# A change to a kernel

A Trainium2 kernel in raw Bass. Each change is traced through the code before it is run; then its result is given, and at the end why.

## The inputs

From the reference program:

~~~python
D_MODEL = 1024
BATCH = 1
SEQ = 512
DEPTH = 2
ATT_HEADS = 8
ATT_HEAD_DIM = 64
ATT_WIDTH = ATT_HEADS * ATT_HEAD_DIM
DILATED_PATTERNS = ((128, 1), (512, 4), (2048, 16))
ATT_BLOCK = 128
ROPE_THETA = 500000.0
ROPE_DIM = ATT_HEAD_DIM // 4
MLSTM_HEADS = 4
MLSTM_HEAD_DIM = 128
MLSTM_WIDTH = MLSTM_HEADS * MLSTM_HEAD_DIM
MLSTM_CHUNK = 64
CONV_WIDTH = 4
FORGET_BIAS = 3.0
D_FF = 4 * D_MODEL
NORM_EPS = 1e-6
COL_AQ = 0
COL_AK = COL_AQ + ATT_WIDTH
COL_AV = COL_AK + ATT_WIDTH
COL_MQ = COL_AV + ATT_WIDTH
COL_MK = COL_MQ + MLSTM_WIDTH
COL_MV = COL_MK + MLSTM_WIDTH
COL_MO = COL_MV + MLSTM_WIDTH
COL_MI = COL_MO + MLSTM_WIDTH
COL_MF = COL_MI + MLSTM_HEADS
COL_GA = COL_MF + MLSTM_HEADS
COL_GB = COL_GA + D_MODEL
D_IN = COL_GB + D_MODEL
DEPTH_2 = 1
SSD_HEADS = 16
SSD_HEAD_DIM = 64
SSD_INNER = SSD_HEADS * SSD_HEAD_DIM
SSD_GROUPS = 2
SSD_STATE = 128
SSD_CONV_DIM = SSD_INNER + 2 * SSD_GROUPS * SSD_STATE
SSD_CHUNK = 128
ATT_KV_HEADS = 2
IDX_HEADS = 4
def setup_inputs(seed=0):
    out = dict(first_inputs(seed))
    for name, value in second_inputs(seed + 1).items():
        if name != "x":
            out[name + "_2"] = value
    return out
def setup_inputs(seed=0):
    import zlib
    import numpy as np
    out = dict(_drawn_inputs(seed))
    spreads = {}
    factors = {'conv_b': 3.061}
    for name, (base, spread) in spreads.items():
        noise = np.random.default_rng([zlib.crc32(name.encode()), seed]).standard_normal(out[name].shape)
        drawn = base * np.exp(spread * noise) if base else spread * noise
        out[name] = jnp.asarray(drawn.astype(out[name].dtype))
    for name, factor in factors.items():
        out[name] = (out[name] * factor).astype(out[name].dtype)
    return out
~~~

## The kernel

This version passes the check below. Parts that the changes do not touch are left out, as marked.

~~~python
import math
from contextlib import ExitStack
import numpy as np
import concourse.bass as bass
from concourse import mybir
F32 = mybir.dt.float32
F32R = mybir.dt.float32r
I32 = mybir.dt.int32
ACT = mybir.ActivationFunctionType
ALU = mybir.AluOpType
AX = mybir.AxisListType
P = 128
T = 512
TT = T // P
D = 1024
KD = D // P
DEPTH = 2
EPS = 1e-6
BIG = 1e30
SLOT = 2048
UC = SLOT // KD
UT = UC // P
ARENA = 25728
HEADS, HD = 8, 64
MH, MD = 4, 128
CONV = 4
DFF = 4 * D
AQ, AK, AV, MQ, MK, MV, MO = (512 * i for i in range(7))
# ... lines 29 to 33 left out
ROPE_THETA, ROPE_DIM = 500000.0, HD // 4
# ... lines 35 to 46 left out
FF2 = 2816
TOPK = 128
# ... lines 49 to 55 stand in the diff
C_END = C_CNT + len(WINDOWS) * 16
def up32(n):
    return (n + 31) // 32 * 32
def constants():
    c = np.zeros((P, C_END), np.float32)
# ... lines 61 to 73 stand in the diff
    for b in range(TT):
        dist = i[:, None] - i[None, :] + (TT - 1 - b) * P
        n = sum(((dist >= 0) & (dist % dil == 0) & (dist <= win)).astype(int) for win, dil in PATTERNS)
# ... lines 77 to 83 stand in the diff
        c[:, C_CNT + 16 * g:C_CNT + 16 * (g + 1)] = 1.0 / np.minimum(np.arange(1, 17), w)
    return c
class Stage:
    side, begin, budget = None, 0, 0
    def __init__(self, k, name, prev):
        self.k, self.name, self.prev, self.ends = k, name, prev, []
        self.base = dict(k.tallies.get(name, {}))
    def beside(self, side, begin, budget):
        self.side, self.begin, self.budget = side, begin, budget
# ... lines 93 to 95 left out
    def side_pe(self, pe, n, steps):
        if self.side:
            self.side.emit_pe(pe, self.share(n + 1, steps))
    def side_out(self, who, eng, n, steps):
        if self.side:
            self.side.emit_out(who, eng, self.share(n, steps))
    def sem(self, name):
        key = f"{self.name}_{name}"
        if key not in self.k.named:
            self.k.named[key] = self.k.new_sem(key)
        return self.k.named[key]
    def at(self, name, n):
        return self.sem(name), n + self.base.get(name, 0)
    def tally(self):
        return {}
    def settle(self):
        total = self.k.tallies.setdefault(self.name, {})
        for name, n in self.tally().items():
            total[name] = total.get(name, 0) + n
    def join(self, eng):
        for p in self.prev:
            for s, v in p.ends:
                eng.wait_ge(s, v)
    def sp(self, e): pass
# ... lines 120 to 122 left out
class Kern:
    def __init__(self, nc, ctx):
        self.nc, self.ctx, self.named, self.tallies, self.tiles = nc, ctx, {}, {}, {}
        self.top = (nc.sbuf_base + 31) // 32 * 32
    def new_sem(self, name):
        return self.ctx.enter_context(self.nc.semaphore(name))
    def at(self, name, off, cols, dt=F32, parts=P):
        assert off + cols <= self.arena_words, (name, off, cols)
        key = name, off, cols, dt, parts
        if key not in self.tiles:
            same = sum(1 for known in self.tiles if known[0] == name)
            self.tiles[key] = self.nc.alloc_sbuf_tensor_at(f"{name}_{same}" if same else name, [parts, cols], dt,
                                                           offset=self.arena + 4 * off)
        return self.tiles[key]
# ... lines 137 to 142 left out
    def const(self, c):
        return self.cst[:, c:c + P]
    def col(self, c):
        return self.pall[:, c:c + 1]
# ... lines 147 to 168 left out
def load_unit(k, sp, u0, du, src, cols):
    slot = k.slot(u0)
    if not (isinstance(du, int) and u0 + du < 2):
        sp.wait_ge(k.split, du * CHUNKS + (u0 - 1) * CHUNKS)
    n = src.shape[1]
    dst = k.wraw[:, slot * SLOT:slot * SLOT + n * cols].rearrange("p (k n) -> p k n", n=cols)
# ... lines 175 to 248 left out
class Hand(Stage):
    ACC, SUMS, RSTD = 5, 6, 7
    def __init__(self, k, prev, tile, w, at, rstd, seed=KD - 1):
        super().__init__(k, "hand", prev)
        self.tile, self.w, self.rstd, self.seed = tile, w, rstd, seed
        self.order = [t for t in range(KD) if t != seed]
        self.sq = [k.at(f"hand_square{t}", at + t * T, T)[:, :] for t in range(KD)]
        self.acc = self.sq[seed]
        self.diag = self.sq[self.order[1]]
        self.ahead = None
        self.ends = [self.at("rstd", 1), self.at("recip", 1)]
# ... lines 260 to 266 left out
        act.activation(self.k.hh(t), self.x(t), ACT.Copy, scale=self.w(t)).then_inc(self.sem("hi"), 1)
# ... lines 268 to 275 left out
    def add(self, dve, n):
        t, ps = self.order[n], self.k.ps[:, self.ACC, :]
        dve.wait_ge(*self.at("squared", max(t, self.seed) + 1))
        if n:
            dve.wait_ge(*self.at("added", n))
        out = self.acc if n == KD - 2 else ps
        dve.tensor_tensor(out, ps, self.sq[t], ALU.add).then_inc(self.sem("added"), 1)
# ... lines 283 to 305 left out
    def act(self, act):
# ... lines 307 to 311 left out
        act.activation(k.root[:, 0:TT], k.ps[:, self.SUMS, 0:TT], ACT.Sqrt, bias=k.eps[:, 0:1],
                       scale=1.0 / D).then_inc(self.sem("root"), 1)
# ... lines 314 to 325 left out
class TwoNorms(Hand):
    FIRST, ACC2 = 5, 4
    def __init__(self, k, prev, tile, w, w1, w1sq, at, rstd):
        super().__init__(k, prev, tile, w, at, rstd)
        self.w1, self.w1sq = w1, w1sq
        self.acc2, self.diag2 = self.sq[self.order[0]], self.sq[self.order[2]]
        self.r1, self.r2 = k.stat[:, 0:TT], k.stat[:, TT:2 * TT]
        self.m2, self.root2 = k.stat[:, 2 * TT:3 * TT], k.stat[:, 3 * TT:4 * TT]
# ... lines 334 to 336 left out
        t, ps = self.order[n], self.k.ps[:, self.ACC2, :]
# ... lines 338 to 362 left out
    def act(self, act):
# ... lines 364 to 368 left out
        act.activation(k.root[:, 0:TT], k.ps[:, self.SUMS, 0:TT], ACT.Sqrt, bias=k.eps[:, 0:1],
                       scale=1.0 / D).then_inc(self.sem("root"), 1)
        act.wait_ge(*self.at("first", 3))
        act.activation(self.root2, self.m2, ACT.Sqrt, bias=k.eps[:, 0:1], scale=1.0 / D)\
# ... lines 373 to 391 left out
    def __init__(self, k, hand):
        super().__init__(k, "first_norm", [])
        self.hand = hand
        self.ends = [hand.at("normed", KD)]
# ... lines 396 to 402 left out
class LastNorm(Hand):
    SUMS, SLOTS = 7, 3
    def __init__(self, k, prev, tile, w, at):
        super(Hand, self).__init__(k, "hand", prev)
        self.tile, self.w = tile, w
        self.sq = [k.at(f"last_square{t}", at + t * T, T)[:, :] for t in range(self.SLOTS)]
        self.acc = k.at("last_sum", at + self.SLOTS * T, T)[:, :]
        self.ends = [self.at("recip", 1)]
    def tile_act(self, act, t):
# ... lines 412 to 416 left out
        act.activation(self.x(t), self.x(t), ACT.Copy, scale=self.w(t)).then_inc(self.sem("hi"), 1)
# ... lines 418 to 422 left out
    def add(self, dve, t):
        dve.wait_ge(*self.at("squared", t + 1))
        if t > 1:
            dve.wait_ge(*self.at("added", t - 1))
        dve.tensor_tensor(self.acc, self.acc, self.sq[(t - 1) % self.SLOTS], ALU.add).then_inc(self.sem("added"), 1)
    def act(self, act):
        k = self.k
        act.activation(k.eps[:, 4:5], k.eps[:, 0:1], ACT.Sqrt)
        act.wait_ge(*self.at("sums", 1))
# ... lines 432 to 439 stand in the diff
        super().__init__(k, name, prev)
        self.units, self.jobs, self.pieces = [], [], []
        self.pos = {"pe": 0, "act": 0, "dve": 0}
        self.joined = set()
        self.early = self.posts = 0
        self.hand, self.before, self.hooks = hand, before, {}
# ... lines 446 to 448 left out
    def unit(self, src, kt, cols, xh, xl, jobs):
# ... lines 450 to 454 left out
        for job in jobs:
            job.n, job.u, job.kt, job.cols, job.xh, job.xl = len(self.jobs), u, kt, cols, xh, xl
            job.last, job.lead, job.chunked = job is jobs[-1], lead, short and job is jobs[0]
            if job.n < 4:
                job.need = [*job.need, self.before.tile(job.n)]
# ... lines 460 to 481 left out
    def ends_at(self, upto=None):
        n = sum(1 for job in self.jobs if upto is None or job.end <= upto)
        ends = [self.at(f"bank{b}", (n + 3 - b) // 4) for b in range(min(4, n))]
        return ends + [self.posted(self.jobs[n - 1])] if self.jobs[n - 1].posts else ends
    def read(self, job):
        return self.at(f"bank{job.n % 4}", job.n // 4 + 1)
    def posted(self, job):
        return self.at("post", job.posts)
    def sp(self, sp):
# ... lines 491 to 494 left out
        if who not in self.joined:
            self.joined.add(who)
            self.join(eng)
    def done(self, eng, job):
        if job.last:
            eng.wait_ge(self.k.unit_used, job.u + 1)
        else:
            eng.wait_ge(*self.at("job", job.early))
    def lead_pe(self, pe, jobs):
        k = self.k
        for job in jobs:
# ... lines 506 to 508 left out
                [k.unit_used if job.last else self.sem("job") for job in jobs])
# ... lines 510 to 520 left out
    def step_pe(self, pe, job, t, i):
# ... lines 522 to 524 left out
        if job.chunked and t in (None, t0) and i and parts(i, job.cols) > parts(i - 1, job.cols):
# ... lines 526 to 538 left out
        else:
            _, t1, off, width, pitch = job.tm
# ... lines 541 to 550 left out
            mm.then_inc(k.unit_used if job.last else self.sem("job"), 1)
    def emit_out(self, who, eng, upto):
        while self.pos[who] < len(self.jobs) and self.jobs[self.pos[who]].end <= upto:
# ... lines 554 to 556 left out
            if job.who == who:
                self.done(eng, job)
                job.evac(eng, job.n % 4).then_inc(self.sem(f"bank{job.n % 4}"), 1)
            if who == "act":
                if job.last and not job.lead and job.u + 2 < self.k.units:
                    hi_unit(self.k, eng, job.u + 2, 0)
# ... lines 563 to 568 stand in the diff
        self.jobs, self.upto = jobs, upto or len(jobs.pieces)
        self.ends = [e for p in prev for e in p.ends] + jobs.ends_at(ends or upto)
    def pe(self, pe):
        self.jobs.emit_pe(pe, self.upto)
    def act(self, act):
        self.jobs.emit_out("act", act, self.upto)
# ... lines 575 to 615 stand in the diff
        self.q, self.kk, self.v, self.mask, self.yhi, self.ylo, self.bias = q, kk, v, mask, yhi, ylo, bias
        self.ns = k.at(f"{name}_negscores", ns, 2 * T)
# ... lines 618 to 622 left out
        self.ends = [self.at("lo", self.pairs)]
        self.steps = 3 * (self.N + 3)
    PROBS, TURNED, ROW = TT * (TT + 1) // 2 * P, 13 * P, 3 * P
# ... lines 626 to 636 left out
    def pe(self, pe):
        k = self.k
        self.join(pe)
        for n in range(self.N + 3):
# ... lines 641 to 663 left out
            if 0 <= m < self.N:
                for j in range(2):
# ... lines 666 to 671 left out
                    tr.then_inc(self.sem("turned"), 1)
# ... lines 673 to 706 left out
    def act(self, act):
        k = self.k
        self.join(act)
        for n in range(self.N + 3):
# ... lines 711 to 728 left out
            if 0 <= m < self.N:
                p, i = divmod(m, TT)
                for j in range(2):
# ... lines 732 to 735 left out
                    dst = self.pt[:, a:a + (i + 1) * self.ROW].rearrange("p (b q) -> p b q", q=self.ROW)
# ... lines 737 to 739 left out
class Conv(Stage):
    def __init__(self, k, name, prev, src, dst, tiles, wcol, bcol, jobs, ahead):
        super().__init__(k, name, prev)
        self.src, self.dst, self.tiles, self.wcol, self.bcol = src, dst, tiles, wcol, bcol
        self.jobs, self.ahead = jobs, 2 * ahead
        self.ends = [self.at("silu", tiles)]
# ... lines 746 to 751 left out
        job = self.jobs[t]
        return self.side.posted(job) if job.post else self.side.read(job)
    def act(self, act):
        k = self.k
        self.join(act)
        for p in range(0, self.tiles + self.ahead, 2):
            if p < self.tiles:
                self.side.emit_out("act", act, self.jobs[p + 1].end)
            for t in range(p, min(p + 2, self.tiles)):
                act.wait_ge(*self.ready(t))
                act.activation(self.dst[:, t * T:(t + 1) * T], self.tap(t, 0), ACT.Identity,
                               bias=k.col(self.bcol + t), scale=k.col(self.wcol + t))\
# ... lines 764 to 792 left out
    def __init__(self, k, name, prev, tmp, out, w, pre, also=None):
        super().__init__(k, name, prev)
        self.also = also
        self.tmp, self.out, self.w, self.pre = tmp, out, w, pre
        self.ends = [self.at("step", 11)]
# ... lines 798 to 839 left out
    def __init__(self, k, name, prev, rows, p0, n, out):
        super().__init__(k, name, prev)
        self.rows, self.p0, self.n, self.out = rows, p0, n, out
        self.ends = [self.at("cols", 1)]
# ... lines 844 to 851 left out
        tr.then_inc(self.sem("turned"), 1)
# ... lines 853 to 857 left out
    def __init__(self, k, name, prev, sp, g8):
        super().__init__(k, name, prev)
        self.spf, self.g8 = sp, g8
        self.ends = [self.at("emt", 1)]
# ... lines 862 to 869 left out
        tr.then_inc(self.sem("rows"), 1)
# ... lines 871 to 907 left out
        act.activation(k.acol[:, 16:32], k.ps[:, 7, 0:16], ACT.Exp).then_inc(self.sem("emt"), 1)
# ... lines 909 to 914 left out
        self.conv = conv
        self.qk, self.v, self.mo, self.yhi, self.ylo, self.ncol = qk, v, mo, yhi, ylo, ncol
# ... lines 917 to 923 left out
        self.ends = [self.at("lo", MH), self.at("hi", MH)]
# ... lines 925 to 983 left out
        st = k.stat
# ... lines 985 to 1092 left out
    def __init__(self, k, name, hand, before, g, merged):
        super().__init__(k, name, [hand], hand, before)
        self.g, self.merged, self.gated, self.rstd = g, merged, 0, hand.rstd
        self.users = [None] * 4
        self.final = {}
    def tally(self):
        return {**super().tally(), "gated": self.gated}
    def gate(self, wgate, half, bias=None, free=()):
        k = self.k
        self.gates = []
# ... lines 1103 to 1118 left out
    def up(self, wup, kt, y, half, add, need=(), free=()):
# ... lines 1120 to 1145 left out
    def __init__(self, k, name, prev, x, hi, lo, upto, tile, part=None):
        super().__init__(k, name, prev)
        self.x, self.hi, self.lo, self.upto, self.tile = x, hi, lo, upto, tile
        self.t0 = part.upto if part else 0
        if part:
            self.base = part.base
        self.ends = [self.at("lo", upto)]
# ... lines 1153 to 1169 left out
    def __init__(self, k, name, prev, w, x, xh, xl, read):
        super().__init__(k, name, prev)
        self.read = read
        self.w, self.x, self.xh, self.xl = w, x, xh, xl
        self.u0 = units(k, 4)
        self.ends = [self.at("added", 8)]
# ... lines 1176 to 1223 left out
    def __init__(self, k, prev, hand, lead, free, src, n, fhi, flo, scr):
        super().__init__(k, "up", prev)
        self.rstd, self.lead, self.free = hand.rstd, hand if lead else None, free
        self.src, self.n, self.fhi, self.flo = src, n, fhi, flo
        self.r = scr[0]
        self.f = scr[1]
        self.u0 = units(k, n)
        self.ends = [self.at("lo", n), self.at("hi", n)]
        self.banks = [self.at("r", n)]
# ... lines 1233 to 1303 left out
    def __init__(self, k, name, hand, free, src, n, fhi, flo, scr):
        super().__init__(k, name, [hand])
        self.lead, self.rstd, self.free = hand, hand.rstd, free
        self.src, self.n, self.fhi, self.flo = src, n, fhi, flo
        self.r, self.f = scr[0][:, :], scr[1][:, :]
        self.u0 = units(k, 2 * n)
        self.ends = [self.at("lo", n), self.at("hi", n)]
        self.banks = [self.at("a", n), self.at("b", n)]
# ... lines 1312 to 1373 left out
class Down(Stage):
    hand = None
    def __init__(self, k, name, prev, up, src, n, fhi, flo):
        super().__init__(k, name, prev)
        self.up = up
        self.src, self.n, self.fhi, self.flo = src, n, fhi, flo
        self.u0 = units(k, n)
        self.ends = [self.at("added", 8)]
# ... lines 1382 to 1385 left out
    def sp(self, sp):
# ... lines 1387 to 1454 left out
class Params(Stage):
    def __init__(self, k, name, sets, norm, at):
        super().__init__(k, name, [])
        self.sets, self.norm = sets, norm
        self.prow = [k.at(f"{name}_rows{i}", at + i * P, P) for i in range(len(sets))]
        self.nrow = k.at(f"{name}_norm", at + len(sets) * P, P)
        self.ends = [self.at("cols", 1 + len(sets) + 2 + DEPTH)]
    def turn_norm(self, pe):
        k = self.k
        pe.transpose(k.ps[:, 7, 0:KD], self.nrow[0:KD, :], k.const(C_ID)[0:KD, 0:KD])\
          .then_inc(self.sem("turned"), 1)
    def norm_dve(self, dve):
        k = self.k
        dve.wait_ge(*self.at("turned", 1))
        dve.tensor_copy(k.first[:, :], k.ps[:, 7, 0:KD]).then_inc(self.sem("cols"), 1)
    def turn(self, pe):
        k = self.k
        pe.wait_ge(*self.at("landed", 16 * sum(len(rows) for rows, _ in self.sets)))
# ... lines 1473 to 1475 left out
        tr.then_inc(self.sem("turned"), 1)
    def dve(self, dve):
        k = self.k
        dve.wait_ge(*self.at("turned", 2))
        for i, (_, dst) in enumerate(self.sets):
            dve.tensor_copy(dst, k.ps[:, 7, i * P:i * P + NPC]).then_inc(self.sem("cols"), 1)
        dve.wait_ge(*self.at("cols", 1 + len(self.sets)))
# ... lines 1483 to 1486 left out
        for l in range(DEPTH):
            a = l * NPC + B1 + 24
            dve.tensor_scalar(k.hbias[:, l * 20:l * 20 + 20], k.pall[:, a:a + 20], 0.5, None, ALU.mult)\
               .then_inc(self.sem("cols"), 1)
class Loads(Stage):
    def __init__(self, k, name, prev, params, angles, table, units):
        super().__init__(k, name, prev)
# ... lines 1494 to 1507 stand in the diff
        self.bcasts = bcasts
        self.ends = [self.at("landed", 16 * len(bcasts))]
    def tally(self):
        return {"landed": 16 * len(self.bcasts)}
    def act(self, act):
        for dst, src in self.bcasts:
            act.dma_start(dst, src).then_inc(self.sem("landed"), 16)
class Fill(Stage):
    def __init__(self, k, name, prev, fills):
        super().__init__(k, name, prev)
        self.fills = fills
        self.ends = [self.at("filled", len(fills))]
# ... lines 1520 to 1525 left out
class Setup(Stage):
    def __init__(self, k, name, prev, x, params, loads):
        super().__init__(k, name, prev)
        self.x, self.params, self.loads = x, params, loads
        self.xtm = k.at("setup_x", 0, TT * D)
        self.ends = [loads.at("table", 16)]
    def tile(self, t):
        return self.at("fm_dve" if t % 2 else "fm_act", t // 2 + 1)
    def pe(self, pe):
        k = self.k
        pe.wait_ge(*self.loads.at("identity", 32))
        self.params.turn_norm(pe)
        for t in range(TT):
            pe.wait_ge(*self.at(f"x{t}", 16))
            for c in range(KD):
                if t == 0 and c == KD - 1:
                    pe.wait_ge(*self.params.at("cols", 1))
                tr = pe.transpose(k.ps[:, c, t * P:(t + 1) * P],
                                  self.xtm[:, t * D + c * P:t * D + (c + 1) * P], k.const(C_ID))
                if t == TT - 1:
                    tr.then_inc(self.sem("turned"), 1)
    def act(self, act):
# ... lines 1548 to 1552 left out
        act.wait_ge(*self.params.at("cols", 1))
        for c in range(0, KD, 2):
            act.wait_ge(*self.at("turned", c + 1))
# ... lines 1556 to 1559 left out
        for t in range(KD):
            self.hand.square(act, t)
        self.hand.ahead = 2
# ... lines 1563 to 1568 stand in the diff
            dve.tensor_copy(k.xT[:, c * T:(c + 1) * T], k.ps[:, c, :]).then_inc(self.sem("fm_dve"), 1)
        dve.wait_ge(*self.params.at("cols", 1))
        for t in range(4):
            self.hand.lo(dve, t)
        self.hand.last_dve(dve)
class Angles(Stage):
# ... lines 1575 to 1582 stand in the diff
        sp.dma_start(self.posi[:, :], self.positions.broadcast_to([P, T])).then_inc(self.sem("pos"), 16)
    def dve(self, dve):
# ... lines 1585 to 1608 left out
class Rotary(Stage):
    def __init__(self, k, name, prev, angles):
        super().__init__(k, name, prev)
        self.rs, self.rc = angles.w[2], angles.w[3]
        self.ends = [self.at("cos", 1)]
    def act(self, act):
        k = self.k
        self.join(act)
        act.activation(k.sin[:, :], self.rs[:, :], ACT.Sin).then_inc(self.sem("sines"), 1)
        act.activation(k.cos[:, :], self.rc[:, :], ACT.Sin).then_inc(self.sem("sines"), 1)
    def dve(self, dve):
        k = self.k
        dve.wait_ge(*self.at("sines", 2))
        dve.tensor_scalar(k.cos[:, :], k.cos[:, :], k.cst[:, C_MSK:C_MSK + 1], k.cst[:, C_UNM:C_UNM + 1],
                          ALU.mult, ALU.add).then_inc(self.sem("cos"), 1)
class DtPrep(Stage):
    STEPS = 8
    def __init__(self, k, name, prev, rows, s):
        super().__init__(k, name, prev)
        self.rows, self.s = rows, s
        self.ends = [self.at("scan", 10), self.at("exps", 3)]
    def pe(self, pe):
# ... lines 1631 to 1636 left out
        tr.then_inc(self.sem("rows"), 1)
# ... lines 1638 to 1655 left out
    def dve(self, dve):
# ... lines 1657 to 1659 left out
        dve.memset(self.rows[:, T:2 * T], 0.0).then_inc(self.sem("clear"), 1)
# ... lines 1661 to 1664 left out
        dve.wait_ge(*self.at("rows", 1))
        dve.tensor_copy(self.rows[0:SH, 0:T], k.ps[0:SH, 4, :]).then_inc(step, 1)
# ... lines 1667 to 1683 left out
class SsdPrep(Stage):
    def __init__(self, k, name, prev, conv, c, xs, bt, cb):
        super().__init__(k, name, prev)
        self.conv, self.c, self.xs, self.bt, self.cb = conv, c, xs, bt, cb
        self.ends = [self.at("tm_act", 5), self.at("tm_dve", 5), self.at("cb", 2)]
# ... lines 1689 to 1699 left out
            tr.then_inc(self.sem("turned"), 1)
# ... lines 1701 to 1709 left out
    def tm(self, c):
# ... lines 1711 to 1738 left out
        self.c, self.xs, self.bt, self.cb, self.rows, self.s, self.sz = c, xs, bt, cb, rows, s, sz
# ... lines 1740 to 1745 left out
        self.ends = [self.at("normed", TT)]
# ... lines 1747 to 1888 left out
    def __init__(self, k, name, prev, y, wcol, yhi, ylo):
        super().__init__(k, name, prev)
        self.y, self.wcol, self.yhi, self.ylo = y, wcol, yhi, ylo
        self.ends = [self.at("lo", KD)]
# ... lines 1893 to 1903 left out
            tr.then_inc(self.sem("turned"), 1)
# ... lines 1905 to 1925 left out
    def __init__(self, k, name, prev, u, a, b, pooled, wsrc, w, scol, yhi, ylo):
        super().__init__(k, name, prev)
        self.u, self.ab, self.pooled, self.wsrc, self.w = u, (a, b), pooled, wsrc, w
        self.scol, self.yhi, self.ylo = scol, yhi, ylo
        self.ends = [self.at("lo", len(WINDOWS))]
# ... lines 1931 to 1983 left out
class Keys:
    def __init__(self, ends):
        self.ends = ends
class Dup(Stage):
    def __init__(self, k, name, prev, pairs):
        super().__init__(k, name, prev)
        self.pairs = pairs
        self.ends = [self.at("copied", 16 * len(pairs))]
    def act(self, act):
        self.join(act)
        for dst, src in self.pairs:
            act.dma_start(dst, src).then_inc(self.sem("copied"), 16)
class Select(Stage):
    def __init__(self, k, name, prev, qi, ki, wi, r, sc, m8):
        super().__init__(k, name, prev)
        self.qi, self.ki, self.wi, self.r, self.sc, self.m8 = qi, ki, wi, r, sc, m8
        self.ends = [self.at("mask", TT - 1)]
# ... lines 2001 to 2070 left out
class Store(Stage):
    def __init__(self, k, name, prev, norm, out):
        super().__init__(k, name, prev)
        self.norm, self.out = norm, out
        self.y = k.at("store_y", 0, TT * D)
    def pe(self, pe):
        k = self.k
        for t in range(TT):
            for c in range(KD):
# ... lines 2080 to 2087 left out
                if c % 4 == 3:
                    tr.then_inc(self.sem("turned"), 1)
# ... lines 2090 to 2093 left out
    def act(self, act):
        k = self.k
        self.join(act)
        for t in range(TT):
            act.wait_ge(*self.at("turned", 2 * t + 1))
            act.activation(self.half(t, 0), k.ps[:, 2 * t, :], ACT.Copy, scale=k.rtok[:, t:t + 1])\
               .then_inc(self.sem("low"), 1)
    def dve(self, dve):
        k = self.k
        self.join(dve)
        for t in range(TT):
            dve.wait_ge(*self.at("turned", 2 * t + 2))
            dve.tensor_scalar(self.half(t, 1), k.ps[:, 2 * t + 1, :], k.rtok[:, t:t + 1], None, ALU.mult)\
               .then_inc(self.sem("high"), 1)
    def sp(self, sp):
        for t in range(TT):
            sp.wait_ge(*self.at("low", t + 1))
            sp.wait_ge(*self.at("high", t + 1))
            sp.dma_start(self.out[0, t * P:(t + 1) * P, :], self.y[:, t * D:(t + 1) * D])\
              .then_inc(self.sem("stored"), 16)
        sp.wait_ge(*self.at("stored", 16 * TT))
# ... lines 2115 to 2118 left out
def rows_of(w, l, a, n):
    return w[bass.ds(l, 1), a:a + n * P].rearrange("l (a p) -> (l a) p", p=P)
# ... lines 2121 to 2143 left out
NPC = 104
NMIX, CW, CB, MN, NMLP, B1, B2 = 0, 8, 40, 48, 52, 60, 88
S_FIN1, S_N1, S_CW, S_CB, S_SN, S_PS, S_N2, S_FIN2 = 0, 8, 16, 64, 76, 84, 88, 96
def adder(k, st):
    def add(cls, *a, prev=None, **kw):
        stage = cls(k, *a[:1], st[-1:] if prev is None else prev, *a[1:], **kw)
        stage.settle()
        st.append(stage)
        return stage
    return add
def first_steps(k, A, table, st):
    sets = []
    for l in range(DEPTH + 1):
        if l < DEPTH:
            rows = [(rows_of(A["norm_mix_w"], l, 0, 8), NMIX, 8),
# ... lines 2159 to 2161 left out
                    (rows_of(A["b_in"], l, GA, 16), B2, 16)]
        else:
            rows = [(A["final_norm_w"].rearrange("(a p) -> a p", p=P), S_FIN1, 8),
                    (rows_of(A["norm1_w_2"], 0, 0, 8), S_N1, 8),
                    (A["conv_w_2"][0].rearrange("j (a p) -> (j a) p", p=P), S_CW, 48),
                    (rows_of(A["conv_b_2"], 0, 0, 12), S_CB, 12), (rows_of(A["ssd_norm_w_2"], 0, 0, 8), S_SN, 8),
# ... lines 2168 to 2175 stand in the diff
    st += [loads, setup]
    return setup, angles, params
def norm_col(k, l, c):
    return lambda t: k.col(l * NPC + c + t)
def first_layer(k, l, A, st, before, setup, angles, params):
    add = adder(k, st)
    o_qk, o_v = 0, 4096
# ... lines 2183 to 2185 left out
    o_ya = up32(o_cv + 8 * (T + CONV - 1))
    o_scr = o_ya + 4096
    o_vb = o_scr + 6144
    c0 = l * NPC
    qk = k.at("qk", o_qk, 8 * T)
    v = k.at("v", o_v, TT * 512)
    mv = k.at("mv", o_mv, TT * MH * (MD + 1))
    mo = k.at("mo", o_mo, 4 * T)
    cv = k.at("conv_in", o_cv, 8 * (T + CONV - 1))
    mqk = k.at("conv_out", o_qk, 8 * T)
    vb = k.at("token_bias", o_vb, 520)
    rstd = k.at("rstd", 25184, T)[:, :]
# ... lines 2198 to 2203 stand in the diff
                              20480, rstd)
    hand.settle()
    st += [hand] if l else [params, hand]
    spread = add(Spread, "spread", [(vb[:, a:a + n], A["b_in"][l:l + 1, c:c + n].broadcast_to([P, n]))
                                        for a, c, n in ((0, MV, 512), (512, MI, 8))])
# ... lines 2209 to 2215 stand in the diff
    if l == 0:
        side.prev = [hand, params]
    def plain(c0, cols, jobs):
        return side.unit(weight(w_in, l, 0, D, c0, cols), KD, cols, k.hh, k.hl, jobs)
    def scaled(dst, c, post=None, waits=()):
        def evac(dve, bank):
            for s, n in waits:
# ... lines 2223 to 2230 stand in the diff
            return dve.tensor_tensor(dst, k.ps[:, bank, :].rearrange("p (t f) -> p t f", t=2),
                                     k.rtok[:, 2 * half:2 * half + 2].unsqueeze(2).broadcast_to([P, 2, UC]), ALU.mult)
        return Job("dve", evac, tm=(2 * half, 2 * half + 2, 0, UC, UC))
    def conv_in(t):
        a = t * (T + CONV - 1) + CONV - 1
        return biased(cv[:, a:a + T], t, B1 + 12 + t)
    def values(j, half):
        def evac(dve, bank):
            for s, n in spread.ends:
                dve.wait_ge(s, n)
            bias = vb[:, j * UC:(j + 1) * UC].rearrange("p (h d) -> p h d", d=MD)
# ... lines 2242 to 2248 left out
    def out_gate(t, waits=()):
        dst = mo[:, t * T:(t + 1) * T]
        return scaled(dst, t, lambda act: act.activation(
            dst, dst, ACT.Tanh, scale=0.5, bias=k.hbias[:, l * 20 + t:l * 20 + t + 1]), waits)
    g8 = k.small[:, 0:32]
    grows = k.at("input_forget_rows", o_mo + 3 * T, T)
    def gate_out(dve, cols):
        for s, n in spread.ends:
            dve.wait_ge(s, n)
# ... lines 2258 to 2265 stand in the diff
        grows[0:8, :], k.ps[0:8, bank, :], rstd[0:8], ALU.mult), c=0, rows=8)])
    for j in range(2):
        qkv_at = plain(AV + j * UC, UC, [att_values(j, 0), att_values(j, 1)])
    for j in range(4):
        plain(MQ + j * UC, UC, [conv_in(2 * j), conv_in(2 * j + 1)])
# ... lines 2271 to 2274 left out
    def tiles(x):
        return lambda i: x[:, i * T:(i + 1) * T]
    def gate(n, half, free):
        gcol, b0 = ((GA, 4), (GB, 12))[n]
        side.gate(lambda c: weight(w_in, l, 0, D, gcol + c, UC), half,
                  bias=lambda t: k.hbias[:, l * 20 + b0 + t:l * 20 + b0 + t + 1], free=free)
    def up(n, half, need, free):
        w, y = (("w_proj_att", ya), ("w_proj_mlstm", yb))[n]
        side.up(lambda c, cols: weight(A[w], l, 0, 512, c, cols), 4, (tiles(y[0]), tiles(y[1])), half, n > 0,
                need=need, free=free)
# ... lines 2285 to 2287 left out
    rest = add(Rest, "to_gates", side, gates_at + BESIDE1["turn"], gates_at, prev=[])
    at = gates_at + BESIDE1["turn"]
    if l == 0:
        rotary = Rotary(k, "rotary", [angles], angles)
# ... lines 2292 to 2296 left out
        -1.0, None, ALU.mult))
    at = forget.beside(side, at, BESIDE1["forget"])
# ... lines 2299 to 2318 stand in the diff
    mlstm.mo_ready = [side.posted(side.jobs[-1])]
    gate(0, 1, ())
    up(0, 1, (), ())
    gate(1, 0, ())
    up(1, 0, mlstm.ends, ())
# ... lines 2324 to 2329 left out
    at = mlstm.beside(side, at, BESIDE1["mlstm"])
# ... lines 2331 to 2342 left out
    before = proj
    for half in range(2):
# ... lines 2345 to 2348 left out
        before = add(Down, "down", up, lambda j, i, half=half: weight(
            A["w_ff2"], l, i * 256 + (half * DFF // 2 + j * 256), 256, 0, D), 8, *f)
    return before
def second_layer(k, A, out, st, before):
    add = adder(k, st)
    l = 0
    c0 = DEPTH * NPC
# ... lines 2356 to 2358 left out
    o_scr = o_c + 12 * T
# ... lines 2360 to 2367 left out
    rows = k.at("s_rows", o_rows, 2 * T)
    sm = k.at("s_small", o_small, 576)
    s, at = {}, 0
# ... lines 2371 to 2378 left out
    before.hand = hand = TwoNorms(k, [before], before.tile, lambda t: k.fw[:, t:t + 1],
                                  lambda t: k.col(c0 + S_FIN1 + t), lambda t: k.fw[:, KD + t:KD + t + 1], 20480, rstd)
# ... lines 2381 to 2402 left out
    side = Branches(k, "side", hand, before, g, merged)
    def plain(c0, cols, jobs):
        return side.unit(weight(w_in, l, 0, D, c0, cols), KD, cols, k.hh, k.hl, jobs)
    def silu_z(j, half):
        def evac(act, bank):
# ... lines 2408 to 2413 left out
    def scaled(dve, dst, bank, p=slice(0, P), scale=1.0):
        return dve.scalar_tensor_tensor(dst, k.ps[p, bank, :], scale, rstd[p], ALU.mult, ALU.mult)
    def copy(dst, c, scale=1.0):
# ... lines 2417 to 2428 left out
        for sem, n in spread.ends:
# ... lines 2430 to 2454 left out
    side.hooks = {4: [hand.sums], 8: [hand.spread]}
# ... lines 2456 to 2462 left out
    at = dt_at + BESIDE2["turn"]
# ... lines 2464 to 2466 left out
        for sem, n in spread.ends:
# ... lines 2468 to 2470 left out
    at = dt.beside(side, at, BESIDE2["dt"])
# ... lines 2472 to 2474 left out
    at = decay.beside(side, at, BESIDE2["decay"])
    conv = add(Conv, "conv", xbc, c, 12, c0 + S_CW, c0 + S_CB, xbc_jobs, 1, prev=[fill])
    at = conv.beside(side, at, BESIDE2["conv"])
    prep = add(SsdPrep, "prep", conv, c, xs, bt, cb, prev=[decay])
    assert xbc_jobs[-1].end <= at < z_at
    at = prep.beside(side, at, z_at - at)
    both = Dup(k, "dup_keys", [Keys(keys)], [(ki[HD:P, :], ki[0:HD, :])])
    both.settle()
    ssd = add(Ssd, "ssd", c, xs, bt, cb, rows, s, sz, o_scr, z_jobs, both, prev=[prep, decay])
    at = ssd.beside(side, z_at, BESIDE2["ssd"])
# ... lines 2485 to 2487 left out
    at = ssd_out.beside(side, at, q_at + 2 * UT * KD // 2 - at)
# ... lines 2489 to 2492 left out
        for half in range(2):
# ... lines 2494 to 2506 left out
    at = sel.beside(side, at, BESIDE2["select"])
# ... lines 2508 to 2510 left out
    att = add(Attention, "att", lambda h: q[h % 2 * HD:(h % 2 + 1) * HD, h // 2 * T:(h // 2 + 1) * T],
              lambda h: kd[h // 4][h % 2 * HD:(h % 2 + 1) * HD, :],
              lambda b, h: v[:, b * P + h // 4 * HD:b * P + (h // 4 + 1) * HD],
              lambda i: sel.score(i) if i else k.const(C_QK), o_scr, o_scr + 12 * T, yahi, yalo)
# ... lines 2515 to 2591 left out
~~~

## The check

Each version is built for the chip and then run in the instruction-level simulator with its race detector on. The run must end, and the outputs must be finite and agree with the reference within bounds. A version can fail by a data race, a semaphore race, a deadlock, NaN or inf, wrong values, a read of memory that it has not written, or a refusal by the build. The simulator fills memory that was never written with NaN and refuses most reads of bytes that still belong to an earlier tile. The race detector takes semaphore waits and drains, with what follows from them, as order. Queue order serves between TensorE's matmuls and transposes, except in the row-tile case below; on another engine it does not order a compute instruction's write after an earlier compute instruction's read, whatever the distance. It also counts as data races, when nothing orders them, two engines on one PSUM bank and 32-partition quadrant, reads included; two matmuls from different row tiles of one tiling mode into one bank and quadrant; and two Pool instructions in which different Q7 cores both read or both write the same 16 partitions, the cores being counted from each operand's start partition. A wait on an engine's compute instruction covers its earlier compute instructions. Most reads of SBUF or PSUM bytes last written under another tensor's name are refused, padding included.

## Change 1, to the kernel above

~~~diff
--- before.py
+++ after.py
@@ -49,7 +49,7 @@
 TAKEN = -3e38
 WINDOWS = (2, 4, 8, 16)
 C_ID, C_ONE = 0, P
-C_ROT, C_QK, C_ST, C_KEEP, C_PAT = (P + 8 + P * i for i in range(5))
+C_QK, C_ST, C_KEEP, C_PAT = (P + 8 + P * i for i in range(4))
 C_INV = C_PAT + TT * P
 C_MSK, C_UNM = C_INV + 1, C_INV + 2
 C_CNT = C_INV + 3
@@ -61,13 +61,6 @@
     i = np.arange(P)
     c[:, C_ID:C_ID + P] = np.eye(P)
     c[:, C_ONE:C_ONE + 8] = 1.0
-    half = ROPE_DIM // 2
-    for p in range(P):
-        d = p % HD
-        if d < half:
-            c[p + half, C_ROT + p] = -1.0
-        elif d < ROPE_DIM:
-            c[p - half, C_ROT + p] = 1.0
     c[:, C_QK:C_QK + P] = np.where(i[None, :] > i[:, None], BIG, 0.0)
     c[:, C_ST:C_ST + P] = np.where(i[:, None] > i[None, :], BIG, 0.0)
     c[:, C_KEEP:C_KEEP + P] = i[:, None] <= i[None, :]
@@ -77,7 +70,8 @@
         c[:, C_PAT + b * P:C_PAT + (b + 1) * P] = np.where(n > 0, -np.log(np.maximum(n, 1)), BIG)
     d = i % HD
     inv = np.float32(ROPE_THETA) ** (-np.arange(0, ROPE_DIM, 2, dtype=np.float32) / np.float32(ROPE_DIM))
-    c[:, C_INV] = np.where(d < ROPE_DIM, inv[d % half], 0.0)
+    half = ROPE_DIM // 2
+    c[:, C_INV] = np.where(d < ROPE_DIM, np.where(d < half, -inv[d % half], inv[d % half]), 0.0)
     c[:, C_MSK] = d < ROPE_DIM
     c[:, C_UNM] = d >= ROPE_DIM
     for g, w in enumerate(WINDOWS):
@@ -432,8 +426,9 @@
         act.activation(k.root[:, 0:TT], k.ps[:, self.SUMS, 0:TT], ACT.Sqrt, bias=k.eps[:, 0:1],
                        scale=1.0 / D).then_inc(self.sem("root"), 1)
 class Job:
-    def __init__(self, who, evac, c=None, tm=None, need=(), rows=P, post=None):
+    def __init__(self, who, evac, c=None, tm=None, need=(), rows=P, post=None, move=None):
         self.who, self.evac, self.c, self.tm, self.need, self.rows, self.post = who, evac, c, tm, need, rows, post
+        self.move = move
 class Jobs(Stage):
     PIECE = 6
     def __init__(self, k, name, prev, hand, before):
@@ -563,6 +558,9 @@
                 if job.post:
                     eng.wait_ge(*self.read(job))
                     job.post(eng).then_inc(self.sem("post"), 1)
+                if job.move:
+                    eng.wait_ge(*self.posted(job))
+                    job.move(eng)
 class Rest(Stage):
     def __init__(self, k, name, prev, jobs, upto=None, ends=None):
         super().__init__(k, name, prev)
@@ -575,41 +573,45 @@
     def dve(self, dve):
         self.jobs.emit_out("dve", dve, self.upto)
 class Rope(Stage):
-    def __init__(self, k, name, prev, qk, t1, t2, gates):
+    UNITS = 4
+    def __init__(self, k, name, prev, qk, swapped):
         super().__init__(k, name, prev)
-        self.qk, self.t1, self.t2, self.gates = qk, t1, t2, gates
-        self.ends = [self.at("turned", 8)]
+        self.qk, self.swapped = qk, swapped
+        self.ends = [self.at("turned", self.UNITS)]
     def tally(self):
-        return {"cos": 8, "swapped": 8, "sin": 8, "turned": 8}
+        return {"swapped": 64 * self.UNITS, "cos": self.UNITS, "sin": self.UNITS, "turned": self.UNITS}
+    def move(self, j):
+        half, w = ROPE_DIM // 2, slice(2 * j * T, (2 * j + 2) * T)
+        def issue(act):
+            for h in (0, HD):
+                act.dma_start(self.swapped[h:h + half, w], self.qk[h + half:h + 2 * half, w])\
+                   .then_inc(self.sem("swapped"), 16)
+                act.dma_start(self.swapped[h + half:h + 2 * half, w], self.qk[h:h + half, w])\
+                   .then_inc(self.sem("swapped"), 16)
+        return issue
     def pe(self, pe):
-        k = self.k
-        self.join(pe)
-        for t in range(8):
-            if t == 2:
-                pe.wait_ge(*self.gates.at("emt", 1))
-            if t >= 4:
-                pe.wait_ge(*self.at("sin", t - 3))
-            pe.matmul(k.ps[:, 4 + t % 4, :], k.const(C_ROT), self.qk[:, t * T:(t + 1) * T],
-                      start=True, stop=True).then_inc(self.sem("swapped"), 1)
-            self.side_pe(pe, t, 8)
+        self.side_pe(pe, 0, 1)
     def dve(self, dve):
         k = self.k
         self.join(dve)
-        for t in range(8):
-            self.side_out("dve", dve, t, 8)
-            scale = -HD ** -0.5 if t < 4 else 1.0
-            a, b = (x[:, t % 2 * T:(t % 2 + 1) * T] for x in (self.t1, self.t2))
-            tile = self.qk[:, t * T:(t + 1) * T]
-            dve.scalar_tensor_tensor(a, tile, scale, k.cos[:, :], ALU.mult, ALU.mult)\
+        both = lambda x: x.unsqueeze(1).broadcast_to([P, 2, T])
+        for j in range(self.UNITS):
+            self.side_out("dve", dve, j, self.UNITS)
+            scale = -HD ** -0.5 if j < self.UNITS // 2 else 1.0
+            w = slice(2 * j * T, (2 * j + 2) * T)
+            tiles, swapped = (x[:, w].rearrange("p (a b) -> p a b", b=T) for x in (self.qk, self.swapped))
+            if j == 0:
+                dve.wait_ge(*self.at("swapped", 64 * self.UNITS))
+            dve.scalar_tensor_tensor(tiles, tiles, scale, both(k.cos[:, :]), ALU.mult, ALU.mult)\
                .then_inc(self.sem("cos"), 1)
-            dve.wait_ge(*self.at("swapped", t + 1))
-            dve.scalar_tensor_tensor(b, k.ps[:, 4 + t % 4, :], scale, k.sin[:, :], ALU.mult, ALU.mult)\
+            dve.scalar_tensor_tensor(swapped, swapped, scale, both(k.sin[:, :]), ALU.mult, ALU.mult)\
                .then_inc(self.sem("sin"), 1)
-            dve.wait_ge(*self.at("cos", t + 1))
-            dve.wait_ge(*self.at("sin", t + 1))
-            dve.tensor_tensor(tile, a, b, ALU.add).then_inc(self.sem("turned"), 1)
+            dve.wait_ge(*self.at("cos", j + 1))
+            dve.wait_ge(*self.at("sin", j + 1))
+            dve.tensor_tensor(tiles, tiles, swapped, ALU.add).then_inc(self.sem("turned"), 1)
+        self.side_out("dve", dve, 1, 1)
     def act(self, act):
-        self.side_out("act", act, 7, 8)
+        self.side_out("act", act, 1, 1)
 class Attention(Stage):
     def __init__(self, k, name, prev, q, kk, v, mask, scr, ns, yhi, ylo, bias=None):
         super().__init__(k, name, prev)
@@ -1494,14 +1496,14 @@
         self.params, self.angles, self.table, self.units = params, angles, table, units
     def sp(self, sp):
         k, p = self.k, self.params
-        sp.dma_start(k.cst[:, 0:C_ROT], self.table[:, 0:C_ROT]).then_inc(self.sem("identity"), 16)
+        sp.dma_start(k.cst[:, 0:C_QK], self.table[:, 0:C_QK]).then_inc(self.sem("identity"), 16)
         sp.dma_start(p.nrow[0:KD, :], p.norm).then_inc(self.sem("identity"), 16)
         load_unit(k, sp, 0, 0, *self.units[0])
         for prow, (rows, _) in zip(p.prow, p.sets):
             for src, r, n in rows:
                 sp.dma_start(prow[r:r + n, :], src).then_inc(p.sem("landed"), 16)
         self.angles.loads(sp)
-        sp.dma_start(k.cst[:, C_ROT:C_INV], self.table[:, C_ROT:C_INV]).then_inc(self.sem("table"), 16)
+        sp.dma_start(k.cst[:, C_QK:C_INV], self.table[:, C_QK:C_INV]).then_inc(self.sem("table"), 16)
 class Spread(Stage):
     def __init__(self, k, name, prev, bcasts):
         super().__init__(k, name, prev)
@@ -1563,6 +1565,7 @@
     def dve(self, dve):
         k = self.k
         dve.memset(k.eps[:, :], EPS)
+        dve.memset(self.swapped, 0.0)
         self.params.norm_dve(dve)
         for c in range(1, KD, 2):
             dve.wait_ge(*self.at("turned", c + 1))
@@ -1575,8 +1578,8 @@
     def __init__(self, k, name, prev, positions, table, at):
         super().__init__(k, name, prev)
         self.positions, self.table = positions, table
-        self.posi = k.at("setup_positions", at, T, I32)
-        self.w = [k.at(f"setup_w{i}", at + (i + 1) * T, T) for i in range(4)]
+        self.posi = k.at("setup_positions", at[0], T, I32)
+        self.w = [k.at(f"setup_w{i}", a, T) for i, a in enumerate(at[1:])]
         self.ends = [self.at("step", 16)]
     def loads(self, sp):
         sp.dma_start(self.k.cst[:, C_INV:C_END], self.table[:, C_INV:C_END]).then_inc(self.sem("pos"), 16)
@@ -2168,8 +2171,8 @@
                     (rows_of(A["pool_scale_2"], 0, 0, 4), S_PS, 4), (rows_of(A["norm2_w_2"], 0, 0, 8), S_N2, 8),
                     (A["final_norm_w_2"].rearrange("(a p) -> a p", p=P), S_FIN2, 8)]
         sets.append((rows, k.pall[:, l * NPC:(l + 1) * NPC]))
-    angles = Angles(k, "angles", [], A["positions"], table, 14400)
-    params = Params(k, "all_params", sets, rows_of(A["norm_mix_w"], 0, 0, KD), 16960)
+    angles = Angles(k, "angles", [], A["positions"], table, (4096, 4608, 5120, 8224, 8736))
+    params = Params(k, "all_params", sets, rows_of(A["norm_mix_w"], 0, 0, KD), 19008)
     loads = Loads(k, "loads", [], params, angles, table, [(weight(A["w_in"], 0, 0, D, AQ, UC), UC)])
     setup = Setup(k, "setup", [], A["x"], params, loads)
     params.free = setup.tile(KD - 1)
@@ -2198,6 +2201,9 @@
     tmp = k.at("softplus_tmp", o_scr, 512)
     k.gr = k.at("gate_rows", o_scr + Mlstm.H_AT, 3 * T)
     k.gm = k.at("gate_maxima", o_mo + 2 * T, T)
+    swapped = k.at("rope_swapped", o_ya, 8 * T)
+    if l == 0:
+        setup.swapped = swapped[:, :]
     ya = [k.at(f"ya_{p}", o_ya + i * 2048, 2048, F32R) for i, p in enumerate(("hi", "lo"))]
     yb = [k.at(f"yb_{p}", o_qk + i * 2048, 2048, F32R) for i, p in enumerate(("hi", "lo"))]
     before.hand = hand = Hand(k, [before], before.tile, norm_col(k, l, NMIX) if l else lambda t: k.first[:, t:t + 1],
@@ -2209,7 +2215,7 @@
     mv4 = mv[:, :].rearrange("p (t h d) -> p t h d", h=MH, d=MD + 1)
     cv3 = cv[:, :].rearrange("p (t w) -> p t w", w=T + CONV - 1)
     fill = add(Fill, "fill", [(mv[:, :].rearrange("p (g d) -> p g d", d=MD + 1)[:, :, MD:MD + 1], 1.0),
-                              (cv3[:, :, 0:CONV - 1], 0.0)], prev=[])
+                              (cv3[:, :, 0:CONV - 1], 0.0)] + ([(swapped[:, :], 0.0)] if l else []), prev=[])
     w_in = A["w_in"]
     g, merged = k.at("gate", o_scr + Mlstm.SCRATCH, 4 * T), k.at("merged", o_cv, 8 * T)
     side = Branches(k, "side", hand, before, g, merged)
@@ -2223,8 +2229,10 @@
                 dve.wait_ge(s, n)
             return dve.tensor_tensor(dst, k.ps[:, bank, :], rstd, ALU.mult)
         return Job("dve", evac, c=c % UT, post=post)
-    def biased(dst, c, bcol):
-        return scaled(dst, c, lambda act: act.activation(dst, dst, ACT.Identity, bias=k.col(c0 + bcol)))
+    def biased(dst, c, bcol, move=None):
+        job = scaled(dst, c, lambda act: act.activation(dst, dst, ACT.Identity, bias=k.col(c0 + bcol)))
+        job.move = move
+        return job
     def att_values(j, half):
         def evac(dve, bank):
             dst = v[:, :].rearrange("p (t f) -> p t f", t=TT)[:, 2 * half:2 * half + 2, j * UC:(j + 1) * UC]
@@ -2258,8 +2266,10 @@
         return dve.tensor_tensor(
             g8.rearrange("p (t f) -> p t f", f=8), cols.rearrange("p (t f) -> p t f", f=8),
             vb[:, 512:520].unsqueeze(1).broadcast_to([P, TT, 8]), ALU.add)
+    rope = Rope(k, "rope", [], qk, swapped)
     for j in range(4):
-        qk_at = plain(AQ + j * UC, UC, [biased(qk[:, t * T:(t + 1) * T], t, B1 + t) for t in (2 * j, 2 * j + 1)])
+        qk_at = plain(AQ + j * UC, UC, [biased(qk[:, t * T:(t + 1) * T], t, B1 + t, rope.move(j) if t % 2 else None)
+                                        for t in (2 * j, 2 * j + 1)])
     side.hooks = {1: [params.turn], 4: [hand.sums], 8: [hand.spread]} if l == 0 else \
         {1: [hand.sums], side.jobs[2].end: [hand.spread]}
     gates_at = plain(MI, 8, [Job("dve", lambda dve, bank: dve.tensor_tensor(
@@ -2299,20 +2309,21 @@
     gates = add(Gates, "decay", spf, g8)
     at = gates.beside(side, at, BESIDE1["gates"])
     rest = add(Rest, "to_rope", side, max(at, qkv_at), qk_at, prev=[])
-    t1, t2 = k.at("rope_cos", o_scr, 2 * T), k.at("rope_sin", o_scr + 2 * T, 2 * T)
-    rope = add(Rope, "rope", qk, t1, t2, gates, prev=[rest, setup, rotary] if l == 0 else [rest])
+    rope.prev = [rest, setup, rotary] if l == 0 else [rest]
+    rope.settle()
+    st.append(rope)
     at = rope.beside(side, max(at, qkv_at), BESIDE1["rope"])
     def head(x, t0):
         return lambda h: x[h % 2 * HD:(h % 2 + 1) * HD, (t0 + h // 2) * T:(t0 + h // 2 + 1) * T]
     att = add(Attention, "att", head(qk, 0), head(qk, 4), lambda b, h: v[:, b * 512 + h * HD:b * 512 + (h + 1) * HD],
               lambda i: k.cst[:, C_PAT + (TT - 1 - i) * P:C_PAT + TT * P], o_scr, o_mo, *ya,
-              bias=lambda p: k.col(c0 + B1 + 8 + p), prev=[rope, Keys(side.ends_at(qkv_at))])
+              bias=lambda p: k.col(c0 + B1 + 8 + p), prev=[rope, gates, Keys(side.ends_at(qkv_at))])
     at = att.beside(side, at, BESIDE1["att"])
     conv = Conv(k, "conv", [att], cv, mqk, 8, c0 + CW, c0 + CB, cv_jobs, 4)
     conv.settle()
     st.append(conv)
     at = conv.beside(side, at, BESIDE1["conv"])
-    mlstm = Mlstm(k, "mlstm", [att, gates], conv, mqk, mv, mo, [], o_scr, o_v, *yb, c0 + MN)
+    mlstm = Mlstm(k, "mlstm", [att], conv, mqk, mv, mo, [], o_scr, o_v, *yb, c0 + MN)
     gate(0, 0, att.ends)
     up(0, 0, att.ends, conv.ends)
     plain(MO + UC, UC, [out_gate(2, [mlstm.at("spread", MH)]), out_gate(3)])
~~~

### Trace

1. The hunks in order.
- Constants: `C_ROT` is dropped, so `C_QK` = 136 and later columns move down by 128.
- The rotation matrix goes; `C_INV` is negated for d < 8.
- `Job` gains `move`; `emit_out` on ACT waits `posted(job)`, then calls `move`.
- `Rope`: matmuls on banks 4 to 7 are replaced by 16 ACT DMAs from `qk` into `swapped` on semaphore `swapped`; DVE works in place in 4 units.
- `Loads`: table ranges split at `C_QK`.
- `Setup.dve`: memset of `swapped`, no increment.
- `Angles` takes five offsets; `Params` moves to 19008.
- `swapped` = `rope_swapped` at `o_ya`, 4096 words; `Fill` clears it for l = 1.
- `biased` carries `move`; `rope` is built early and settled later.
- `gates` moves from `rope` and `mlstm` into `att.prev`.

2. Values. The old matmul gave out[p] = -x[p+8] for d < 8 and x[p-8] for 8 ≤ d < 16. The DMAs give swapped[h+d] = qk[h+8+d] and swapped[h+8+d] = qk[h+d]. With the frequency negated, sine flips sign for d < 8 and cosine is unchanged, which gives the same product. The range reduction in `Angles.dve` is left out, so its handling of negative angles is not traced. For d ≥ 16 the angle is 0, so `swapped` times sin 0 needs finite bytes; the memset and the fill supply zeros. The scale is negative for j = 0, 1, tiles 0 to 3, matching the old `t < 4`.

3. The count on `swapped`. Each `issue` makes 2 × 2 DMAs of 16, so 64 per unit and 256 per layer; `tally` says `64 * self.UNITS` = 256. DVE waits once at j = 0 for 256 plus base. `rope` for l = 1 is built after layer 0 settled, so its base is 256 and it waits for 512. Could a partial count pass? The Trainium skill, DMA: Bandwidth & Descriptors, warns that intermediate values on a shared semaphore say nothing about which bytes landed; the wait here is for the full sum, which only all 16 DMAs reach. Layer 1's increments follow its own jobs, which follow layer 0's output, so they cannot fill layer 0's count.

4. DMA reads of `qk`. `move(j)` reads tiles 2j and 2j+1 and is attached to the odd job. ACT waits `posted(job)` of that job; tile 2j's post is an earlier ACT instruction, covered by the same wait. The in-place DVE write `scalar_tensor_tensor(tiles, tiles, ...)` stands after the wait for 256, so all DMA reads of `qk` finish before it. Deadlock? All four moves are emitted with jobs ending at or before `qk_at`, well before the `rope` stage, and depend on nothing from it.

5. DMA writes against the layer 0 memset. `dve.memset(self.swapped, 0.0)` has no increment. Is it ordered before the first DMA? The next DVE instruction with an increment is `norm_dve`'s copy on `cols`, and ACT runs `act.wait_ge(*self.params.at("cols", 1))` in `Setup.act`. That wait covers the earlier memset. In addition the post waits `read(job)`, a DVE evacuation, before each move.

6. DMA writes against the layer 1 fill. `Fill` has `prev=[]` and its engine method is left out (lines 1520 to 1525). `fill` stands in `st` before every stage that emits side jobs. If it is on DVE, the `read(job)` wait covers it; the engine is not printed. Whether the fill follows the last readers of those bytes in layer 0's MLP also rests on left-out lines. The existing `mv` and `cv3` fills carry no `prev` either, but they cover other bytes, so this point remains open.

7. Placement at setup. `o_ya` = up32(`o_cv` + 8 × 515); `o_mv`, `o_mo`, `o_cv` are left out. If packed: `mv` 4 × 4 × 129 = 2064 words from 6144 to 8208, `mo` from 8224 (the value that appears in the new offsets) to 10272, `cv` to 14392, `o_ya` = 14400, the old `Angles` offset. Then `swapped` spans 14400 to 18496, `o_scr` = 18496, and `Params` at 19008 takes 4 × 128 words to 19520, below the squares at 20480. Does `tmp` at 18496 to 19008 touch it? It ends exactly at 19008. `params.turn` fires at hook 1 and its DVE copies precede all later scratch users. The memset therefore overlaps neither `setup_x` (0 to 4096), the angles nor the rows, under this reconstruction.

8. New angle offsets. `posi`, w0, w1 at 4096, 4608, 5120 lie in `v` (4096 to 6144). Is `v` written while they are live? `att_values` evacuations are DVE and come after the eight q/k jobs; `Angles.dve` is on DVE too, and where it is appended (left out near 2290) decides the order. Queue order on DVE does not order a write after a read, but its `step` chain of 16 and `Rotary.join` on `step` 16 bring ACT behind those reads; the jobs near that point are not fully printed. w2, w3 at 8224 and 8736 lie in `mo` words 0 to 1024; `gm` (+1024) and `grows` (+1536) are clear of them. `mo` tiles 0 and 1 are written by `out_gate` jobs placed after the conv inputs, and `Rotary.dve` waits `sines` 2 early, so ACT's reads precede. Attention's `ns` at `o_mo` joins `rope`, whose ends follow `rotary`.

9. Removed waits. Gone are `gates.at("emt", 1)` and `sin` on PE, the first guarding banks 6 and 7, the second banks 4 to 7, for the matmuls that no longer exist. Attention's use of those banks now joins `gates.ends` = `emt` 1 directly. `mlstm` joins `att`, whose ends follow that join. `Rope.pe` no longer joins; it only emits side pieces, which carry their own waits. `side_pe(pe, 0, 1)` asks `share(1, 1)`, and both `side_out(…, 1, 1)` calls ask the same, so the three engines stop at one point.

10. DVE neighbours in `Rope`. Unit j: cos writes `tiles`, sin writes `swapped`, the add waits `cos` j+1 and `sin` j+1 and then reads both; j = 0 needs 1, j = 3 needs 4, and `turned` ends at 4 = `ends`. Units touch disjoint columns. All SBUF operands start at partition 0, with [128, 2, 512] patterns and a step-0 middle dimension on `cos` and `sin`. Later `ya` writes over `swapped` come from `att`, which joins `turned` 4. `swapped` is read only after writes under its own name on all 128 partitions.

11. Weighing. No printed line shows a fault that is certain. The riskiest new access is the ACT DMA write into `swapped` after a clear; for l = 0 it is closed by `act.wait_ge(*self.params.at("cols", 1))`, for l = 1 it rests on `Fill`'s unprinted method. The reuse of `v` by the angle tiles comes second, a possible data race. The forecast is a pass.

Verdict before the run: it passes the check (chance of passing: 66 in 100).

### Result

The version passed the check.

## Why change 1 passed

A near version read memory that it had not written, or went out of bounds:

~~~text
RuntimeError: Attempt to read data for sbuf tensor rope_swapped_88 (id: 45) accessed memory that's potentially conflicting with
  - ff_lo_124 (line 128, 
~~~

From that version to this one:

~~~diff
--- before.py
+++ after.py
@@ -2216,5 +2216,5 @@
     cv3 = cv[:, :].rearrange("p (t w) -> p t w", w=T + CONV - 1)
     fill = add(Fill, "fill", [(mv[:, :].rearrange("p (g d) -> p g d", d=MD + 1)[:, :, MD:MD + 1], 1.0),
-                              (cv3[:, :, 0:CONV - 1], 0.0)], prev=[])
+                              (cv3[:, :, 0:CONV - 1], 0.0)] + ([(swapped[:, :], 0.0)] if l else []), prev=[])
     w_in = A["w_in"]
     g, merged = k.at("gate", o_scr + Mlstm.SCRATCH, 4 * T), k.at("merged", o_cv, 8 * T)
~~~

The easiest place to break is the read of `swapped` on partitions that no DMA writes. `move` fills only partitions 0 to 15 and 64 to 79, 32 of 128, while `dve.scalar_tensor_tensor(swapped, swapped, scale, both(k.sin[:, :]), ...)` reads all 128. The other 96 hold whatever was last written at `o_ya`. By the check's rules, most reads of bytes never written, or last written under another tensor's name, are refused, this DVE read among them, so here each layer clears the buffer under the name `rope_swapped` first. For `l == 0` this is `dve.memset(self.swapped, 0.0)` in `Setup.dve`; for `l == 1` it is `+ ([(swapped[:, :], 0.0)] if l else [])` in the `Fill` call.

The near version lacks that second clear. Its message names `rope_swapped_88` as read and `ff_lo_124` as the conflicting tensor: likely layer 0's MLP tile, which overwrote those bytes before layer 1's `Rope.dve`. The reading instruction is not named; the `sin` product is the likely one.

On a chip (not run) the stale partitions would meet sin 0, since `C_INV` is 0 there, and finite leftovers would add zero. The simulator pass settles nothing about that.

The trace in hindsight. Steps 2 and 10 decided it: partitions with d ≥ 16 need finite bytes written under `rope_swapped`, supplied by the memset and the fill. Step 3's count recomputes: 4 × 16 = 64 per unit, 256 per layer, 512 for layer 1. Step 6 rested on the left-out `Fill` method, step 7 on a reconstructed `o_ya` = 14400, step 8 on the unprinted place of `Angles`, step 2 on the left-out range reduction. The pass settles, for the simulator, that the fill is ordered against layer 0's MLP and the DMAs, that the angle tiles in `v` do not race, and that negative angles give values within bounds.

To carry over. When a reused scratch buffer is filled by DMAs on only some partitions and then read whole, check that in every layer of the loop the other partitions are written under its own name after the previous tenant of those bytes and before the read, and that a clear of the whole buffer also comes before those DMAs.
